# A change to a kernel

A Trainium2 kernel in raw Bass. Each change is traced through the code before it is run; then its result is given, and at the end why.

## The inputs

From the reference program:

~~~python
D_MODEL = 1024
BATCH = 1
SEQ = 512
DEPTH = 2
CHUNK = 64
N_MIXERS = 2
HEAD_SIZE = 64
N_HEADS = D_MODEL // HEAD_SIZE
D_FF = 4 * D_MODEL
CONV_WIDTH = 3
D_DECAY_LORA = 64
D_AAA_LORA = 64
D_MV_LORA = 32
D_GATE_LORA = 160
N_CONV_LAYERS = (DEPTH + 1) // 2
N_RWKV_LAYERS = DEPTH // 2
N_VRES = max(N_RWKV_LAYERS - 1, 0)
N_MOD = 6
NORM_EPS = 1e-6
GN_EPS = 64e-5
N_A_LAYERS = DEPTH // 2
N_B_LAYERS = DEPTH - N_A_LAYERS
GDN_HEADS = 8
GDN_DK = 128
GDN_DV = 128
GDN_KDIM = GDN_HEADS * GDN_DK
GDN_VDIM = GDN_HEADS * GDN_DV
QKV_DIM = 2 * GDN_KDIM + GDN_VDIM
GDN_PROJ_DIM = QKV_DIM + GDN_VDIM + 2 * GDN_HEADS
CONV_WIDTH_2 = 4
SB_HEADS = 8
SB_DH = D_MODEL // SB_HEADS
SB_DIM = SB_HEADS * SB_DH
Q_BLOCK = 128
D_FF_2 = -(-8 * D_MODEL // (3 * 256)) * 256
EPS = 1e-6
_drawn_inputs = setup_inputs
def setup_inputs(seed=0):
    out = dict(first_inputs(seed))
    for name, value in second_inputs(seed + 1).items():
        if name != "x":
            out[name + "_2"] = value
    return out
def setup_inputs(seed=0):
    import zlib
    import numpy as np
    out = dict(_drawn_inputs(seed))
    spreads = {}
    factors = {'rw_w1': 8.0,
     'rw_w2': 8.0,
     'rw_a0': 7.363,
     'rw_a1': 7.137,
     'rw_a2': 7.176,
     'rw_k_k': 2.97,
     'rw_ln_w': 7.011,
     'rw_ln_b': 8.0,
     'attn_norm_2': 5.245,
     'ffn_norm_2': 5.213,
     'gdn_o_gain_2': 8.0,
     'kv_norm_2': 24.507,
     'k_gain_2': 24.186,
     'sb_q_gain_2': 23.656}
    for name, (base, spread) in spreads.items():
        noise = np.random.default_rng([zlib.crc32(name.encode()), seed]).standard_normal(out[name].shape)
        drawn = base * np.exp(spread * noise) if base else spread * noise
        out[name] = __import__('jax').numpy.asarray(drawn.astype(out[name].dtype))
    for name, factor in factors.items():
        out[name] = (out[name] * factor).astype(out[name].dtype)
    return out
~~~

## The kernel

This version passes the check below. Parts that the changes do not touch are left out, as marked.

~~~python
from contextlib import ExitStack
import numpy as np
import concourse.bass as bass
from concourse import mybir
from concourse.alu_op_type import AluOpType as ALU
F32 = mybir.dt.float32
F32R = mybir.dt.float32r
ACT = mybir.ActivationFunctionType
SCRATCH = 4096
P = 128
T = 512
KT = 8
D = 1024
COLS = {}
def _cols():
    at = 0
    for name, n in [("c", 8), ("norm_g", 32), ("final_g", 8), ("ada_b", 96), ("conv_w", 24), ("mu", 48),
                    ("w0", 8), ("a0", 8), ("k_k", 8), ("k_a", 8), ("r_k", 8), ("ln_w", 8), ("ln_b", 8),
                    ("attn_norm", 16), ("ffn_norm", 16), ("kv_norm", 8), ("gconv", 96),
                    ("o_gain", 1), ("k_gain", 1), ("q_gain", 1), ("a_log", 1), ("dt_bias", 1)]:
        COLS[name] = (at, n)
        at += n
    return at
NCOL = _cols()
TAB = {}
NMAIN = 7 * P + 67
def tables():
    i = np.arange(P)[:, None]
    j = np.arange(P)[None, :]
    parts = []
    def put(name, a):
        TAB[name] = (sum(x.shape[1] for x in parts), a.shape[1])
        parts.append(np.ascontiguousarray(np.broadcast_to(a, (P, a.shape[1])), dtype=np.float32))
# ... lines 34 to 42 stand in the diff
    r, j = i % 64, j[:, :64]
    for n in range(1, 6):
        m = 1 << n
        put(f"lw{n}", (r // (2 * m) == j // (2 * m)) & (r % (2 * m) >= m) & (j % (2 * m) < m))
    put("up", (r // 2 == j // 2) & (r < j))
    put("gwm", np.concatenate([(r <= j), -1.0 * (r < j)], axis=1))
    return np.concatenate(parts, axis=1)
NTAB = tables().shape[1]
NSCAN = NTAB - NMAIN
STREAM = {
    "cin": (12, 8, 256), "cout": (4, 8, 256), "m1": (32, 8, 256), "m2": (32, 16, 128),
    "lwa": (1, 8, 256), "lg": (1, 8, 160), "rkv": (12, 8, 256), "wo": (4, 8, 256),
    "gab": (1, 8, 128), "gin": (16, 8, 256), "gout": (4, 8, 256), "kv": (8, 8, 256), "sq": (4, 8, 256),
# ... lines 56 to 91 left out
    def up(self, *step):
        self.n += 1
        if not self.final and step in self.value:
            raise ValueError(f"{self.handle.name} {step} counted twice")
        if self.final and self.value.get(step) != self.n:
            raise ValueError(f"{self.handle.name} {step} counted otherwise")
        self.value[step] = self.n
        return self.handle, 1
    def at(self, *step):
        return self.handle, (self.value[step] if self.final else 1)
class Ring:
    def __init__(self, tiles):
        self.tiles, self.n, self.held = tiles, 0, set()
        self.last, self.turn = [None] * len(tiles), {}
    def use(self, key, tally, *step, hold=False):
        while self.n % len(self.tiles) in self.held:
            self.n += 1
        i = self.n % len(self.tiles)
        self.n += 1
        if hold:
            self.held.add(i)
        if key in self.turn:
            raise ValueError(f"{key} planned twice")
        self.turn[key] = (i, self.last[i], tally)
        self.last[i] = (tally, step)
    def let_go(self, key):
        self.held.discard(self.turn[key][0])
    def tile(self, key):
        return self.tiles[self.turn[key][0]]
    def free(self, key):
        _, last, tally = self.turn[key]
        return last[0].at(*last[1]) if last else (tally.handle, 0)
class Nothing:
    def then_inc(self, sem, n):
        return self
# ... lines 127 to 133 left out
    def wait_ge(self, sem, value):
        pass
# ... lines 136 to 138 left out
    def wait_ge(self, sem, value):
        if self.reached.get(sem.name, 0) < value:
            self.reached[sem.name] = value
            self.e.wait_ge(sem, value)
# ... lines 143 to 161 left out
def build(nc, x, cols, crow, tab, w, lo2, out):
    ctx = ExitStack()
    with ctx:
        at = [SCRATCH + 128]
        def place(name, shape, dt, off=None):
            size = 4 * int(np.prod(shape[1:]))
            if off is None:
                off = at[0]
                at[0] += (size + 31) // 32 * 32
            return nc.alloc_sbuf_tensor_at(name, shape, dt, offset=off)
# ... lines 172 to 175 left out
        w_at = at[0]
# ... lines 177 to 179 left out
        ar_at = at[0]
        at[0] += 67648
        GH = place("GH", [P, 16, T], F32R, ar_at)
        GL = place("GL", [P, 16, T], F32R, ar_at + 32768)
# ... lines 184 to 191 left out
        SM = place("SM", [P, 64], F32)
# ... lines 193 to 195 left out
        W0 = place("W0", [P, 16, D], F32, ar_at)
        HX = place("HX", [P, KT, T], F32, hh_at + 16384)
        CSIL = EX[:, 0:KT]
        U = place("U", [P, 2, T + 2], F32, ar_at + 32768 + 16384)
        CV = place("CV", [P, 2, T], F32, ar_at + 32768 + 16384 + 8192)
# ... lines 201 to 208 left out
        def tb(name, rows=slice(0, P)):
            a, n = TAB[name]
            return TB[rows, a:a + n]
# ... lines 212 to 214 left out
        PS = [ctx.enter_context(nc.psum_tensor(f"ps{i}", [P, 512], F32)) for i in range(8)]
        def semaphore(name):
            return ctx.enter_context(nc.semaphore(name))
# ... lines 218 to 227 left out
        scan_mm, gdn_mm, att_mm = tally("scan_summed"), tally("gdn_summed"), tally("att_summed")
        hi, half, out_act = tally("weight_high"), tally("input_high"), tally("out_activated")
        norm_act, square = tally("norm_activated"), tally("squared")
        scan_act, gdn_act, att_act = tally("scan_activated"), tally("gdn_activated"), tally("att_activated")
        lo, ada = tally("weight_low"), tally("modulation_summed")
        norm_vec, out_vec, res = tally("norm_vector"), tally("out_vector"), tally("residual_added")
        scan_vec, gdn_vec, att_vec = tally("scan_vector"), tally("gdn_vector"), tally("att_vector")
# ... lines 235 to 244 left out
        J = {"conv_in": runs("cin", 0, 12), "conv_out": runs("cout", 0, 4), "r": runs("rkv", 0, 4),
             "k": runs("rkv", 4, 4), "v": runs("rkv", 8, 4), "wo": runs("wo", 0, 4), "ab": runs("gab", 0, 1),
             "gout": runs("gout", 0, 4), "kk": runs("kv", 0, 4), "vv": runs("kv", 4, 4), "qq": runs("sq", 0, 4),
# ... lines 248 to 257 left out
        for tag, js in J.items():
            for n, j in enumerate(js):
# ... lines 260 to 262 left out
                elif tag == "vv":
# ... lines 264 to 277 left out
        big, sml, tmp = Ring(PS[0:4]), Ring(PS[4:8]), Ring([TMP[:, 0, :], TMP[:, 1, :]])
# ... lines 279 to 291 left out
        def scalar_high(e, j):
# ... lines 293 to 295 left out
            e.wait_ge(*(scaled.at("rest") if sched[pos][0] == "lwa" else landed(pos)))
# ... lines 297 to 322 left out
        def vector_scale(e, pos):
# ... lines 324 to 332 left out
            e.tensor_tensor(tile[:, :, 0:P], tile[:, :, 0:P], tile[:, :, P:2 * P],
                            ALU.subtract).then_inc(*scaled.up("rest"))
# ... lines 335 to 338 left out
        def modulation(e, f, tile, before):
# ... lines 340 to 342 left out
            e.tensor_tensor_reduce(out=ADA[:, 2 * d:2 * d + 2, :], in0=tile, in1=CROW[:, :].rearrange("p (a b) -> p a b", a=2),
                                   scale=1.0, scalar=col("ada_b", f), op0=ALU.mult, op1=ALU.add,
# ... lines 345 to 369 left out
        def scalar_square(e, tag, k):
            for t in squares_of(tag):
                scale = 1.0
                if t == "attn0":
                    scale = SM[:, 56 + k:57 + k]
# ... lines 375 to 377 left out
                e.activation(tmp.tile(("square", t, k)) if k else sums_of(t)[:, :], X[:, k, :], ACT.Square,
                             scale=scale).then_inc(*square.up(t, k))
# ... lines 380 to 389 left out
        def scalar_both(e):
# ... lines 391 to 394 left out
            e.activation(SM[:, 48:56], SM[:, 48:56], ACT.Exp, scale=-0.5).then_inc(*norm_act.up("both", "exp"))
        def vector_both(e):
# ... lines 397 to 403 left out
            e.wait_ge(*norm_act.at("both", "exp"))
# ... lines 405 to 410 left out
            e.tensor_tensor(t, t, r, ALU.mult).then_inc(*norm_vec.up("both", "rstd"))
            e.wait_ge(*norm_vec.at("both", "rstd"))
# ... lines 413 to 429 left out
        def scalar_rsqrt(e, into, ps, scale, eps, step, *key):
            n = into.shape[0]
            e.activation(into, ps, ACT.Ln, scale=scale, bias=eps_col(eps)[0:n]).then_inc(*step.up(*key, "ln"))
            e.wait_ge(*step.at(*key, "ln"))
            e.activation(into, into, ACT.Exp, scale=-0.5).then_inc(*step.up(*key, "exp"))
        def vector_rsqrt(e, into, also, ps, scale, eps, step, *key):
# ... lines 436 to 441 left out
            e.scalar_tensor_tensor(out=into, in0=also, scalar=1.5, in1=into, op0=ALU.add,
                                   op1=ALU.mult).then_inc(*step.up(*key, "rstd"))
# ... lines 444 to 447 left out
        def vector_rms(e, tag, eps=1e-6):
            e.wait_ge(*norm_act.at(tag, "exp"))
# ... lines 450 to 458 left out
        def vector_split(e, tag, gcol, bcol, of=None, ks=range(KT)):
            def low(k):
                e.wait_ge(*half.at(tag, k))
                t = tmp.tile(("split", tag, k))
                if bcol:
                    e.scalar_tensor_tensor(out=HL[:, k, :], in0=t, scalar=bcol(k), in1=HH[:, k, :].bitcast(F32),
                                           op0=ALU.add, op1=ALU.subtract).then_inc(*norm_vec.up(tag, "lo", k))
                else:
                    e.tensor_tensor(HL[:, k, :], t, HH[:, k, :].bitcast(F32),
                                    ALU.subtract).then_inc(*norm_vec.up(tag, "lo", k))
            e.wait_ge(s_cols, 16)
            e.wait_ge(*norm_vec.at(of or tag, "rstd"))
# ... lines 471 to 480 left out
        def scalar_split(e, tag, bcol, free, of=None, ks=range(KT)):
# ... lines 482 to 516 left out
        def tensor_dense(e, tag, H, L, high, low, after=None, hooked=True, begun=(0,), norm=None, first=0):
# ... lines 518 to 555 left out
        def vector_low_input(e, tag, k):
            e.wait_ge(*half.at(tag, k))
            e.scalar_tensor_tensor(out=HL[:, k, :], in0=X[:, k, :], scalar=UNSCALED[tag](k),
                                   in1=HH[:, k, :].bitcast(F32), op0=ALU.mult,
                                   op1=ALU.subtract).then_inc(*norm_vec.up(tag, "lo", k))
# ... lines 561 to 582 left out
        def scalar_high_input(e, tag, k, free):
            e.wait_ge(*free)
            e.activation(HH[:, k, :], X[:, k, :], ACT.Identity, scale=UNSCALED[tag](k)).then_inc(*half.up(tag, k))
# ... lines 586 to 630 left out
        def scalar_conv(e):
# ... lines 632 to 656 left out
            for n, j in enumerate(J["conv_in"]):
                scalar_take(e, ("take", j))
                for m in (2 * n, 2 * n + 1):
# ... lines 660 to 665 left out
                    elif m % 6 in (4, 5):
                        e.wait_ge(*out_vec.at("y", m))
                        e.wait_ge(*norm_mm.at("shift", KT - 1))
                        e.activation(GH[:, k, :], CV[:, m % 2, :], ACT.Identity).then_inc(*out_act.up("conv_hi", k))
# ... lines 670 to 675 left out
        def vector_first_low(e, k):
            e.wait_ge(*half.at("conv", k))
            e.wait_ge(*norm_act.at("shift", k))
            e.scalar_tensor_tensor(out=HL[:, k, :], in0=tmp.tile(("split", "conv", k)), scalar=modcol(0, 0, k),
                                   in1=HH[:, k, :].bitcast(F32), op0=ALU.add,
                                   op1=ALU.subtract).then_inc(*norm_vec.up("conv", "lo", k))
        def vector_conv(e):
# ... lines 683 to 690 left out
            e.wait_ge(*norm_vec.at("conv", "rstd"))
# ... lines 692 to 707 left out
            for n, j in enumerate(J["conv_in"]):
                vector_take(e, ("take", j))
                for m in (2 * n, 2 * n + 1):
# ... lines 711 to 731 left out
                    elif m % 6 in (4, 5):
# ... lines 733 to 736 left out
                        e.tensor_tensor(GL[:, k, :], CV[:, f, :], GH[:, k, :].bitcast(F32),
                                        ALU.subtract).then_inc(*out_vec.up("conv_lo", k))
# ... lines 739 to 756 left out
        def scalar_up(e, tag, before):
            for n, j in enumerate(J[tag]):
                scalar_take(e, ("take", j))
                for m in (2 * n, 2 * n + 1):
# ... lines 761 to 768 left out
                    e.activation(GH[:, m, :], t, ACT.Identity).then_inc(*out_act.up(tag, "high", m))
        def vector_up(e, tag):
            for n, j in enumerate(J[tag]):
                vector_take(e, ("take", j))
                for m in (2 * n, 2 * n + 1):
                    e.wait_ge(*out_act.at(tag, "high", m))
                    e.tensor_tensor(GL[:, m, :], tmp.tile((tag, m)), GH[:, m, :].bitcast(F32),
                                    ALU.subtract).then_inc(*out_vec.up(tag, m))
# ... lines 777 to 816 left out
        def scalar_gate(e, tag, before, norm):
            for n, j in enumerate(J[tag]):
# ... lines 819 to 826 left out
                e.activation(GH[:, n, :], t, ACT.Identity).then_inc(*out_act.up(tag, "high", n))
        def vector_gate(e, tag, norm):
            for n, j in enumerate(J[tag]):
                vector_take(e, ("take", j))
                if n == 0 and norm:
                    vector_rms(e, norm)
                    e.wait_ge(*norm_vec.at(norm, "rstd"))
# ... lines 834 to 845 left out
                e.tensor_tensor(GL[:, n, :], t, GH[:, n, :].bitcast(F32),
                                ALU.subtract).then_inc(*out_vec.up(tag, "low", n))
# ... lines 848 to 876 left out
        WA, GA, GB = ADA[:, 0, :], ADA[:, 1, :], GBT[:, :]
# ... lines 878 to 949 left out
        def scalar_lora(e, i):
            _, run, bank, fn, r0, r1 = LORAS[i]
            into = (WA, WA, GA, GB)[i]
            e.wait_ge(*mm.at(run, bank))
            e.activation(into[r0:r1, :], big.tile((run, bank))[r0:r1, :], fn).then_inc(*out_act.up("lora", i))
        def scalar_projections(e):
# ... lines 956 to 958 left out
            for k in range(KT):
# ... lines 960 to 964 left out
                e.activation(PH[:, k, :], HT[:, k, :], ACT.Identity).then_inc(*half.up("h", k))
# ... lines 966 to 985 left out
        def vector_mix(e, tag, n):
            def low(k):
# ... lines 988 to 990 left out
                e.tensor_tensor(HL[:, k, :], tmp.tile(("split", "mix" + tag, k)), HH[:, k, :].bitcast(F32),
                                ALU.subtract).then_inc(*norm_vec.up("mix" + tag, "lo", k))
# ... lines 993 to 1001 left out
        def vector_projections(e):
            vector_gain(e, "rwkv", 16, 1, 1, 24)
            vector_rms(e, "rwkv")
            e.wait_ge(*norm_vec.at("rwkv", "rstd"))
            def low(k):
                e.wait_ge(*half.at("h", k))
                e.tensor_tensor(PL[:, k, :], HT[:, k, :], PH[:, k, :].bitcast(F32),
                                ALU.subtract).then_inc(*norm_vec.up("h", "lo", k))
# ... lines 1010 to 1028 left out
        def pool_projections(e):
# ... lines 1030 to 1032 left out
            for k in range(KT):
                e.wait_ge(*half.at("ht", k))
                e.tensor_tensor(VV[:, k, :], HT[:, k, 0:T], HT[:, k, 1:T + 1],
                                ALU.subtract).then_inc(*scan_pool.up("diff", k))
# ... lines 1037 to 1226 left out
                o = e.matmul(prep_b.tile(("at", m))[rows(hh), 64 * c:64 * c + 64], RI[b][rows(hh), c, 128:192],
                             tb("idk", rows(hh)), start=True, stop=True)
# ... lines 1229 to 1260 left out
        def scalar_pre(e, m):
# ... lines 1262 to 1282 left out
            e.activation(DI, h64(T1), ACT.Exp, scale=-NE).then_inc(*scan_act.up("ep", m))
            e.activation(T3, T1, ACT.Exp, scale=NE).then_inc(*scan_act.up("em", m))
# ... lines 1285 to 1293 left out
            e.activation(RH[b][:, :, 64:128], h64(prep_b.tile(("at", m))[:, :]),
                         ACT.Copy).then_inc(*scan_act.up("at", m))
# ... lines 1296 to 1310 left out
        def vector_pre(e, m):
# ... lines 1312 to 1333 left out
            e.tensor_scalar(T0, T5, 1.0, col("k_a", m), ALU.subtract, ALU.mult).then_inc(*scan_vec.up("k1", m))
# ... lines 1335 to 1372 left out
            e.wait_ge(*scan_pool.at("masked", m, 1))
            e.tensor_tensor(TT[b][:, :, :], BG[b][:, :, 128:192], over(tb2("up"), 8),
                            ALU.mult).then_inc(*scan_vec.up("t00", m))
# ... lines 1376 to 1384 left out
        def pool_pre(e, m):
# ... lines 1386 to 1407 left out
            for g in range(2):
                e.wait_ge(*scan_vec.at("gb", m, g))
                e.tensor_tensor(BG[b][:, 4 * g:4 * g + 4, 64:192], BG[b][:, 4 * g:4 * g + 4, 64:192],
                                over(tb("rwm"), 4), ALU.mult).then_inc(*scan_pool.up("masked", m, g))
# ... lines 1412 to 1417 left out
            e.tensor_tensor(TT[b][:, :, :], TT[b][:, :, :], over(tb("idk"), 8), ALU.add).then_inc(*scan_pool.up("t0", m))
# ... lines 1419 to 1543 left out
        def scalar_post(e, m):
# ... lines 1545 to 1562 left out
            e.activation(HH[:, m, :], KK[:, m, :], ACT.Identity).then_inc(*scan_act.up("high", m))
            yield
        def vector_post(e, m):
# ... lines 1566 to 1593 left out
            e.wait_ge(*scan_act.at("tail", m, "exp"))
            vector_rsqrt(e, RS, RS2, SSQ, 1.0 / 64, 64e-5, scan_vec, "tail", m)
            e.wait_ge(*scan_vec.at("tail", m, "rstd"))
# ... lines 1597 to 1611 left out
            e.tensor_tensor(HL[:, m, :], y, HH[:, m, :].bitcast(F32), ALU.subtract).then_inc(*scan_vec.up("low", m))
# ... lines 1613 to 1661 left out
        def pool_rwkv(e):
            pool_projections(e)
            e.wait_ge(*norm_vec.at("mixv", "t", 7))
            e.memset(RM[:, :], 1.0).then_inc(*scan_pool.up("ones"))
            e.wait_ge(*scan_pool.at("ones"))
# ... lines 1667 to 2021 left out
        def scalar_head(e, h):
            S = SETS[h % 2]
            QK, VG, SQ, SK, WT, OT = S["qk"], S["v"], S["e"], S["w"], S["w"], S["e"]
# ... lines 2025 to 2040 left out
            e.activation(DD[:, :, :], DD[:, :, :], ACT.Exp).then_inc(*gdn_act.up("decays", h))
# ... lines 2042 to 2045 left out
            e.activation(tiny(h, 3), tiny(h, 3), ACT.Exp, scale=-0.5).then_inc(*gdn_act.up("norm", h, "exp"))
# ... lines 2047 to 2074 left out
            e.activation(tiny(h, 7), tiny(h, 7), ACT.Exp, scale=-0.5).then_inc(*gdn_act.up("o", h, "exp"))
# ... lines 2076 to 2078 left out
        def newton(e, into, also, of, *key):
            e.tensor_tensor(also, of, into, ALU.mult).then_inc(*gdn_vec.up(*key, "r"))
# ... lines 2081 to 2084 left out
            e.scalar_tensor_tensor(out=into, in0=also, scalar=1.5, in1=into, op0=ALU.add,
                                   op1=ALU.mult).then_inc(*gdn_vec.up(*key, "rstd"))
        def vector_head(e, h):
# ... lines 2088 to 2113 left out
            e.tensor_tensor(DD[:, :, :], DD[:, :, :], along(GCOL[:, :, h], 64),
                            ALU.subtract).then_inc(*gdn_vec.up("least", h))
# ... lines 2116 to 2130 left out
            e.wait_ge(*gdn_act.at("norm", h, "exp"))
            newton(e, nk, nk2, sk, "norm", h)
            e.wait_ge(*gdn_vec.at("norm", h, "rstd"))
            e.tensor_tensor(inv, sk, nk, ALU.mult).then_inc(*gdn_vec.up("inv", h))
            yield
            e.wait_ge(*gdn_pool.at("masked", h))
# ... lines 2137 to 2141 left out
            e.tensor_tensor(TTh[:, :, :], AL[:, :, 64:128], bc(tg2("up")), ALU.mult).then_inc(*gdn_vec.up("t00", h))
# ... lines 2143 to 2170 left out
            for c in range(8):
                c2, p = c // 2, c % 2
                if c:
                    e.wait_ge(*gdn_mm.at("ws", h, c))
                    e.tensor_tensor(XV[rows(p), c2, :], XV[rows(p), c2, :], gdn_b.tile(("ws", h, c))[rows(p), 0:P],
                                    ALU.subtract).then_inc(*gdn_vec.up("vn", h, c))
# ... lines 2177 to 2196 left out
            e.wait_ge(*gdn_act.at("o", h, "exp"))
            newton(e, f, f2, qs, "o", h)
            e.wait_ge(*gdn_vec.at("o", h, "rstd"))
# ... lines 2200 to 2207 left out
        def pool_head(e, h):
# ... lines 2209 to 2215 left out
            e.tensor_tensor(EE[:, :].rearrange("p (c m t) -> p c m t", c=4, m=2),
                            DD[:, :, None, :].broadcast_to((P, 4, 2, 64)),
                            tg2("gwm").rearrange("p (m t) -> p m t", m=2)[:, None, :, :].broadcast_to((P, 4, 2, 64)),
                            ALU.mult).then_inc(*gdn_pool.up("masked", h))
            yield
            e.wait_ge(*gdn_vec.at("t00", h))
            e.tensor_tensor(TTh[:, :, :], TTh[:, :, :], bc(tb("idk")), ALU.add).then_inc(*gdn_pool.up("t0", h))
# ... lines 2223 to 2236 left out
        def tensor_gdn(e):
# ... lines 2238 to 2247 left out
            for c in range(4):
                e.transpose(sml.tile(("betas",))[:, 8 * c:8 * c + 8], GG[32:40, P * c:P * c + P],
                            tb("ident")[32:40, 32:40])
            for c in range(4):
                e.transpose(ps[:, 8 * c:8 * c + 8], GG[0:8, P * c:P * c + P], tb("ident")[0:8, 0:8])
            ends = GG[0:8, :].rearrange("r (c t) -> r c t", t=64)[:, :, 63]
            for h in range(8):
                o = e.matmul(ps[:, 64 + 8 * h:72 + 8 * h], tb("ident")[0:8, h:h + 1].broadcast_to((8, P)), ends,
# ... lines 2256 to 2262 left out
        def scalar_out(e, k):
            e.wait_ge(*mm.at("gin7", 3))
            e.wait_ge(*gdn_vec.at("of", k))
            e.activation(HH[:, k, :], OF[:, k, :], ACT.Identity).then_inc(*half.up("o", k))
            yield
        def scalar_gdn(e):
# ... lines 2269 to 2276 left out
            e.activation(t[0:8, :], E1[0:8, :], ACT.Abs).then_inc(*gdn_act.up("abs"))
            e.wait_ge(*gdn_act.at("abs"))
            e.activation(t[0:8, :], t[0:8, :], ACT.Exp, scale=-1.0).then_inc(*gdn_act.up("exp"))
            e.wait_ge(*gdn_act.at("exp"))
            e.activation(t[0:8, :], t[0:8, :], ACT.Ln, bias=1.0).then_inc(*gdn_act.up("ln"))
            e.activation(GC[0:8, 192:193], col("a_log")[0:8], ACT.Exp).then_inc(*gdn_act.up("a"))
# ... lines 2283 to 2287 left out
            e.activation(GC[:, 128:160], GC[:, 0:32], ACT.Exp).then_inc(*gdn_act.up("eg"))
            e.activation(GC[:, 160:192], GC[:, 160:192], ACT.Exp).then_inc(*gdn_act.up("ek"))
            e.activation(GC[:, 64:128], GC[:, 64:128], ACT.Exp).then_inc(*gdn_act.up("egl"))
# ... lines 2291 to 2295 left out
        def vector_out(e, k):
            e.wait_ge(*half.at("o", k))
            e.tensor_tensor(HL[:, k, :], OF[:, k, :], HH[:, k, :].bitcast(F32),
                            ALU.subtract).then_inc(*norm_vec.up("o", "lo", k))
            yield
        def vector_gdn(e):
# ... lines 2302 to 2315 left out
            for c in range(8):
                cs = slice(64 * c, 64 * c + 64)
                o = e.tensor_tensor_scan(GG[0:8, cs], tb("ones")[0:8, 0:64], t[0:8, cs], 0.0, ALU.mult, ALU.add)
            o.then_inc(*gdn_vec.up("decay cum"))
            vector_rms(e, "final")
            e.wait_ge(*norm_vec.at("final", "rstd"))
# ... lines 2322 to 2332 left out
            for p in range(2):
                o = e.tensor_tensor(GEK[rows(p)], ends[rows(p), p], GCOL[rows(p)], ALU.subtract)
# ... lines 2335 to 2340 left out
            vector_settle(e, "gdn")
            vector_residual(e, "gout", None, 0, 0, "ffn0")
        def pool_gdn(e):
            e.wait_ge(*mm.at("down11", 7))
            e.memset(UU[:, :, 0:3], 0.0).then_inc(*gdn_pool.up("pad"))
            for b in range(2):
                o = e.memset(SETS[b]["s"][:, 0, :], 0.0)
            o.then_inc(*gdn_pool.up("zero"))
            in_turn(GDN, {"project": no_steps, "head": lambda h: pool_head(e, h), "low": no_steps,
                          "split": no_steps, "gout": no_steps, "take": no_steps})
            pool_squares(e, "ffn0")
        KS = place("KS", [P, 8, T], F32, ar_at)
        VT = place("VT", [P, 4, D], F32, ar_at + 16384)
# ... lines 2354 to 2365 stand in the diff
        RCOL = MOD[:, 0:4]
        def plan_norm(tag, m):
            sml.use((tag, m), att_vec, tag, m, "sum")
            tmp.use((tag, m), att_vec, tag, m, "rstd")
        def plan_normed(tag):
            for n, j in enumerate(J[tag]):
                plan_take(j)
                for m in (2 * n, 2 * n + 1):
                    big.use((tag, m), att_vec, tag, "gain", m)
                    if m:
                        plan_norm(tag, m - 1)
        def plan_attend():
# ... lines 2378 to 2385 stand in the diff
            for n, j in enumerate(J["vv"]):
                plan_take(j)
                for i in range(4 * n, 4 * n + 4):
                    big.use(("vv", i), out_act, "vv", i)
                    if i == 0:
                        sml.use(("rcol",), att_vec, "rcol")
                    if i == 1:
                        plan_norm("kk", 7)
            plan_normed("qq")
            plan_norm("qq", 7)
            plan_upto("attend", number["so", 1])
            plan_attend()
            plan_residual("so", "ffn1")
        def tensor_norm(e, tag, m):
            e.wait_ge(*att_act.at(tag, "square", m))
            e.wait_ge(*sml.free((tag, m)))
            e.matmul(sml.tile((tag, m))[:, :], tb("ones"), SQ[:, m % 2, :], start=True,
                     stop=True).then_inc(*att_mm.up(tag, m))
        def scalar_norm(e, tag, m):
            e.table("natural_log_exp_and_others")
            into, s = SQ[:, m % 2, :], tmp.tile((tag, m))
            e.wait_ge(*att_vec.at(tag, m, "sum"))
            e.activation(into, s, ACT.Ln).then_inc(*att_act.up(tag, m, "ln"))
            e.wait_ge(*att_act.at(tag, m, "ln"))
            e.activation(into, into, ACT.Exp, scale=-0.5).then_inc(*att_act.up(tag, m, "exp"))
        def vector_norm_sum(e, tag, m):
            e.wait_ge(*att_mm.at(tag, m))
            e.wait_ge(*tmp.free((tag, m)))
            e.scalar_tensor_tensor(out=tmp.tile((tag, m)), in0=sml.tile((tag, m))[:, :], scalar=1.0 / P, in1=EX[:, :],
                                   op0=ALU.mult, op1=ALU.add).then_inc(*att_vec.up(tag, m, "sum"))
        def vector_norm(e, tag, m):
            into, rstd, s = NORMED[tag][0], SQ[:, m % 2, :], tmp.tile((tag, m))
            e.wait_ge(*att_act.at(tag, m, "exp"))
            e.tensor_tensor(s, s, rstd, ALU.mult).then_inc(*att_vec.up(tag, m, "r"))
            e.wait_ge(*att_vec.at(tag, m, "r"))
            e.scalar_tensor_tensor(out=s, in0=s, scalar=-0.5, in1=rstd, op0=ALU.mult,
                                   op1=ALU.mult).then_inc(*att_vec.up(tag, m, "s"))
            e.wait_ge(*att_vec.at(tag, m, "s"))
# ... lines 2424 to 2430 stand in the diff
                for m in (2 * n, 2 * n + 1):
                    if m == 1 and tag == "kk":
                        scalar_rms(e, "sb")
                    if m:
                        scalar_norm(e, tag, m - 1)
                    e.wait_ge(*mm.at(tag, m))
                    if m > 1:
                        e.wait_ge(*att_vec.at(tag, "normed", m - 2))
                    elif tag == "qq":
                        e.wait_ge(*att_vec.at("kk", "normed", 6 + m))
                    e.activation(SQ[:, m % 2, :], big.tile((tag, m))[:, :],
                                 ACT.Square).then_inc(*att_act.up(tag, "square", m))
        def vector_normed(e, tag):
            into, gain = NORMED[tag]
            for n, j in enumerate(J[tag]):
                vector_take(e, ("take", j))
                for m in (2 * n, 2 * n + 1):
                    if m == 1 and tag == "kk":
                        vector_rms(e, "sb")
                        e.wait_ge(*norm_vec.at("sb", "eps"))
                    if m:
                        vector_norm_sum(e, tag, m - 1)
                        vector_norm(e, tag, m - 1)
                    e.wait_ge(*att_act.at(tag, "square", m))
# ... lines 2455 to 2468 stand in the diff
                        e.wait_ge(*out_b.free(("o", h)))
                    e.matmul(out_b.tile(("o", h))[:, P * j:T], VT[:, j, P * h:P * h + P], ATT[h % 4][:, 0:T - P * j],
# ... lines 2471 to 2542 stand in the diff
                                        ALU.subtract).then_inc(*att_vec.up("low", h))
        def attended_high(k):
            return att_act.at("high", k)
        def attended_low(k):
            return att_vec.at("low", k)
        def tensor_sb(e):
            tensor_dense(e, "kk", HH, HL, split_high("kv"), split_low("kv"),
                         lambda m: tensor_norm(e, "kk", m - 1) if m else None, norm="sb")
            for n, j in enumerate(J["vv"]):
                wh, wl = halves(j)
                e.wait_ge(*lo.at(j))
                for i in range(4 * n, 4 * n + 4):
                    ps, ts = big.tile(("vv", i)), slice(P * (i % 4), P * (i % 4) + P)
                    e.wait_ge(*big.free(("vv", i)))
                    if i == 0:
                        e.wait_ge(*norm_vec.at("sb", "rstd"))
                        e.wait_ge(*sml.free(("rcol",)))
                        for q in range(4):
                            o = e.matmul(sml.tile(("rcol",))[:, q:q + 1], RST[:, P * q:P * q + P], tb("ident")[:, 0:1],
                                         start=True, stop=True)
                        o.then_inc(*att_mm.up("rcol"))
# ... lines 2564 to 2572 left out
            tensor_dense(e, "qq", HH, HL, split_high("attn1"), split_low("attn1"),
                         lambda m: tensor_norm(e, "qq", m - 1) if m else None)
            tensor_norm(e, "qq", 7)
            tensor_attend(e)
            tensor_dense(e, "so", HH, HL, attended_high, attended_low)
        def scalar_sb(e):
            scalar_normed(e, "kk")
            for n, j in enumerate(J["vv"]):
                scalar_take(e, ("take", j))
                for i in range(4 * n, 4 * n + 4):
# ... lines 2583 to 2588 left out
                    e.wait_ge(*att_vec.at("rcol"))
                    e.activation(VT[:, i % 4, 256 * n:256 * n + 256], big.tile(("vv", i))[:, 0:256], ACT.Identity,
                                 scale=RCOL[:, i % 4:i % 4 + 1]).then_inc(*out_act.up("vv", i))
            scalar_normed(e, "qq")
            scalar_norm(e, "qq", 7)
# ... lines 2594 to 2598 left out
        def vector_sb(e):
            vector_normed(e, "kk")
            for n, j in enumerate(J["vv"]):
                vector_take(e, ("take", j))
                if n == 0:
                    e.wait_ge(*att_mm.at("rcol"))
                    e.tensor_copy(RCOL, sml.tile(("rcol",))[:, 0:4]).then_inc(*att_vec.up("rcol"))
# ... lines 2606 to 2609 left out
            vector_normed(e, "qq")
            vector_norm_sum(e, "qq", 7)
            vector_norm(e, "qq", 7)
# ... lines 2613 to 2615 left out
        def pool_attend(e):
            for h, j in ATTEND:
                if 0 < j < 3:
                    w_ = T - P * j
                    L = LFT[h % 4]
                    e.wait_ge(*att_mm.at("rest", h, j))
                    if j == 1:
                        e.wait_ge(*att_pool.at("carried", h, 2))
                    e.tensor_tensor(L[:, OFF[j] + P:OFF[j] + w_], L[:, OFF[j] + P:OFF[j] + w_],
                                    L[:, OFF[j + 1]:OFF[j + 1] + w_ - P], ALU.add).then_inc(*att_pool.up("carried", h, j))
# ... lines 2626 to 2674 left out
        def sync_program(e):
# ... lines 2676 to 2683 left out
            for pos in range(3, len(sched)):
# ... lines 2685 to 2698 left out
                if sched[pos] == ("so", 2):
                    e.wait_ge(*att_vec.at("low", 7))
# ... lines 2701 to 2725 left out
def layout(inputs):
    def vec(a):
        return np.asarray(a).reshape(-1, P).T
    def chunks(a, c=256):
        a = np.asarray(a)
        k, n = a.shape
        return np.ascontiguousarray(a.reshape(k // P, P, n // c, c).transpose(2, 1, 0, 3)).reshape(n // c, P, -1)
    def rowpad(a):
        z = np.zeros((P, 1), np.float32)
        z[:a.shape[0], 0] = a
        return z
    g = {k: np.asarray(v) for k, v in inputs.items()}
# ... lines 2738 to 2746 left out
    packed = np.concatenate([cols[n] for n in COLS], axis=1).astype(np.float32, copy=False)
    ada = g["ada_w"].transpose(0, 2, 1).reshape(48, 2, P, D).transpose(0, 2, 1, 3).reshape(48, P, 2 * D).copy()
    ada[0:4] = g["ada_w"][0][:, 0:D].reshape(KT, P, 4, 2, P).transpose(2, 1, 3, 0, 4).reshape(4, P, 2 * D)
    def cat(*a):
        return np.concatenate(a, axis=0)
# ... lines 2752 to 2761 left out
    gab = np.concatenate([gin[:, n + 8:n + 16], gin[:, 0:24], gin[:, n:n + 8], gin[:, 0:88]], axis=1)
# ... lines 2763 to 2765 left out
    def gu(a):
        f = a.shape[1] // 2
        return chunks(np.concatenate([a[:, s + i * P:s + i * P + P] for i in range(22) for s in (0, f)], axis=1))
    def m2(a, n):
        return cat(*[chunks(a[i * n * P:(i + 1) * n * P], P) for i in range(2)])
    w = {
        "cin": chunks(np.concatenate(parts, axis=1)), "cout": chunks(g["conv_w_out"][0]),
        "m1": cat(*[chunks(a) for a in g["mlp_w1"]]), "m2": cat(*[m2(a, 16) for a in g["mlp_w2"]]),
        "lwa": chunks(np.concatenate([g["rw_w1"][0], g["rw_a1"][0]] * 2, axis=1)),
        "lg": chunks(g["rw_g1"][0], 160),
        "rkv": cat(*[chunks(a) for a in rkv]), "wo": chunks(g["rw_w_o"][0]),
        "gab": chunks(gab, 128), "gin": chunks(np.concatenate(heads, axis=1)), "gout": chunks(g["gdn_w_out_2"][0]),
# ... lines 2778 to 2781 left out
    lo2 = np.stack([cat(g["rw_w2"][0], g["rw_a2"][0]), g2[0:128], cat(g2[64:160], g2[128:160])], axis=1)
    return {
        "x": g["x"][0].T.reshape(KT, P, T).transpose(1, 0, 2), "cols": packed, "tab": tables(),
        "lo2": lo2, "crow": np.broadcast_to(g["c"].reshape(1, D), (P, D)), **{"w_" + k: v for k, v in w.items()},
    }
def kernel(**inputs):
# ... lines 2788 to 2790 left out
    arrays = {k: np.ascontiguousarray(v) for k, v in layout(inputs).items()}
    t = {k: nc.dram_tensor(k, v.shape, F32, kind="ExternalInput").ap() for k, v in arrays.items()}
    out = nc.dram_tensor("out", (P, KT, T), F32, kind="ExternalOutput").ap()
    build(nc, t["x"], t["cols"], t["crow"], t["tab"], {k: t["w_" + k] for k in STREAM}, t["lo2"], out)
# ... lines 2795 to 2797 left out
~~~

## The check

Each version is built for the chip and then run in the instruction-level simulator with its race detector on. The run must end, and the outputs must be finite and agree with the reference within bounds. A version can fail by a data race, a semaphore race, a deadlock, NaN or inf, wrong values, a read of memory that it has not written, or a refusal by the build. The simulator fills memory that was never written with NaN and refuses most reads of bytes that still belong to an earlier tile.

## Change 1, to the kernel above

~~~diff
--- before.py
+++ after.py
@@ -34,9 +34,9 @@
     put("ones", np.ones((P, P)))
     put("ident", (i == j))
     put("bones", (i // 64 == j // 64))
-    put("tri", (i >= j))
+    put("ntri", -1.0 * (i >= j))
     put("sup", (i < j))
-    put("supi", (i <= j))
+    put("nones", -np.ones((P, P)))
     put("rwm", np.concatenate([(i % 64 <= j[:, :64]), (i % 64 < j[:, :64])], axis=1))
     put("idk", np.concatenate([np.eye(64), np.eye(64)], axis=0))
     put("eps", np.array([[1e-6, 64e-5, 1e-12]]))
@@ -2354,12 +2354,11 @@
         QS = place("QS", [P, 8, T], F32, ar_at + 32768)
         SQ = place("SQ", [P, 2, T], F32, ar_at + 49152)
         LFT = [place(f"LF{b}", [P, 1280], F32, (w_at, ar_at + 49152)[b % 2] + 5120 * (b // 2)) for b in range(4)]
-        ZST = [place(f"ZS{b}", [P, T], F32, (w_at, ar_at + 49152)[b % 2] + 10240 + 2048 * (b // 2)) for b in range(4)]
         ATT = [place(f"AT{b}", [P, T], F32, (w_at, ar_at + 49152)[b % 2] + 14336 + 2048 * (b // 2)) for b in range(4)]
         NORMED = {"kk": (KS, "k_gain"), "qq": (QS, "q_gain")}
         SCALE = P ** -0.5
         OFF = (0, 512, 896, 1152)
-        score_b, rest_b, out_b = Ring(PS[0:2]), Ring(PS[2:4]), Ring(PS[4:8])
+        score_b, out_b = Ring(PS[0:4]), Ring(PS[4:8])
         ATTEND = [(h + i, j) for h in (0, 4) for j in (3, 2, 1, 0) for i in range(4)]
         def unit(t):
             return [ATTEND[t]] if 0 <= t < len(ATTEND) else []
@@ -2378,8 +2377,7 @@
             for h, j in ATTEND:
                 if j == 3:
                     out_b.use(("o", h), att_vec, "low", h)
-                score_b.use(("z", h, j), att_act, "abs", h, j)
-                rest_b.use(("rest", h, j), att_vec, "log", h, j)
+                score_b.use(("z", h, j), att_act, "exp", h, j)
         def plan_sb():
             plan_rms("sb")
             plan_normed("kk")
@@ -2424,7 +2422,11 @@
             e.scalar_tensor_tensor(out=rstd, in0=s, scalar=1.5, in1=rstd, op0=ALU.add,
                                    op1=ALU.mult).then_inc(*att_vec.up(tag, m, "rstd"))
             e.wait_ge(*att_vec.at(tag, m, "rstd"))
-            e.tensor_tensor(into[:, m, :], into[:, m, :], rstd, ALU.mult).then_inc(*att_vec.up(tag, "normed", m))
+            if tag == "qq":
+                e.scalar_tensor_tensor(out=into[:, m, :], in0=into[:, m, :], scalar=SCALE, in1=rstd, op0=ALU.mult,
+                                       op1=ALU.mult).then_inc(*att_vec.up(tag, "normed", m))
+            else:
+                e.tensor_tensor(into[:, m, :], into[:, m, :], rstd, ALU.mult).then_inc(*att_vec.up(tag, "normed", m))
         def scalar_normed(e, tag):
             for n, j in enumerate(J[tag]):
                 scalar_take(e, ("take", j))
@@ -2455,14 +2457,14 @@
                     e.tensor_scalar(into[:, m, :], big.tile((tag, m))[:, :], col(gain), None,
                                     ALU.mult).then_inc(*att_vec.up(tag, "gain", m))
         def tensor_attend(e):
-            for t in range(-1, len(ATTEND) + 4):
+            for t in range(-1, len(ATTEND) + 3):
                 for h, j in unit(t + 1):
                     if j == 3:
                         e.wait_ge(*att_vec.at("qq", "normed", h))
                     e.wait_ge(*score_b.free(("z", h, j)))
                     e.matmul(score_b.tile(("z", h, j))[:, 0:T - P * j], KS[:, h, P * j:P * j + P], QS[:, h, P * j:T],
-                             start=True, stop=True).then_inc(*att_mm.up("z", h, j))
-                for h, j in unit(t - 4):
+                             start=True, stop=False, skip_group_check=True).then_inc(*att_mm.up("z", h, j))
+                for h, j in unit(t - 3):
                     e.wait_ge(*att_vec.at("weight", h, j))
                     if j == 3:
                         e.wait_ge(*out_act.at("vv", 15))
@@ -2471,72 +2473,57 @@
                              start=(j == 3), stop=(j == 0), skip_group_check=True).then_inc(*att_mm.up("o", h, j))
                 for h, j in unit(t - 1):
                     w_ = T - P * j
-                    pr = rest_b.tile(("rest", h, j))
-                    e.wait_ge(*rest_b.free(("rest", h, j)))
+                    ps = score_b.tile(("z", h, j))
                     e.wait_ge(*att_vec.at("fail", h, j))
-                    o = e.matmul(pr[:, 0:w_], tb("tri"), LFT[h % 4][:, OFF[j]:OFF[j] + w_], start=True, stop=(j == 3))
+                    o = e.matmul(ps[:, 0:w_], tb("ntri"), LFT[h % 4][:, OFF[j]:OFF[j] + w_], start=False,
+                                 stop=(j == 3), skip_group_check=True)
                     if j < 3:
                         if j < 2:
                             e.wait_ge(*att_pool.at("carried", h, j + 1))
-                        o = e.matmul(pr[:, P:w_], tb("ones"), LFT[h % 4][:, OFF[j + 1]:OFF[j + 1] + w_ - P],
-                                     start=False, stop=True)
+                        o = e.matmul(ps[:, P:w_], tb("nones"), LFT[h % 4][:, OFF[j + 1]:OFF[j + 1] + w_ - P],
+                                     start=False, stop=True, skip_group_check=True)
                     o.then_inc(*att_mm.up("rest", h, j))
         def scalar_attend(e):
             for t in range(len(ATTEND) + 5):
-                if t == 1:
-                    e.wait_ge(*att_vec.at("qq", "normed", 7))
-                for h, j in unit(t - 3):
-                    Aw = ATT[h % 4][:, 0:T - P * j]
-                    e.wait_ge(*att_vec.at("log", h, j))
-                    e.activation(Aw, Aw, ACT.Exp).then_inc(*att_act.up("exp", h, j))
+                for h, j in unit(t - 2):
+                    w_ = T - P * j
+                    e.wait_ge(*att_mm.at("rest", h, j))
+                    if j < 3:
+                        e.wait_ge(*att_mm.at("o", h, j + 1))
+                    elif h > 3:
+                        e.wait_ge(*att_mm.at("o", h - 4, 0))
+                    e.activation(ATT[h % 4][:, 0:w_], score_b.tile(("z", h, j))[:, 0:w_],
+                                 ACT.Exp).then_inc(*att_act.up("exp", h, j))
                 for h, j in unit(t):
                     w_ = T - P * j
-                    L, Z = LFT[h % 4][:, OFF[j]:OFF[j] + w_], ZST[h % 4][:, 0:w_]
-                    ps = score_b.tile(("z", h, j))
+                    L = LFT[h % 4][:, OFF[j]:OFF[j] + w_]
                     e.wait_ge(*att_mm.at("z", h, j))
-                    if j < 3:
-                        e.wait_ge(*att_vec.at("log", h, j + 1))
-                    elif h > 3:
-                        e.wait_ge(*att_vec.at("log", h - 4, 0))
-                    e.activation(Z, ps[:, 0:w_], ACT.Identity, scale=SCALE).then_inc(*att_act.up("z", h, j))
                     if h > 3:
                         e.wait_ge(*att_mm.at("rest", h - 4, 0))
-                    e.activation(L, ps[:, 0:w_], ACT.Abs, scale=SCALE).then_inc(*att_act.up("abs", h, j))
+                    e.activation(L, score_b.tile(("z", h, j))[:, 0:w_], ACT.Abs).then_inc(*att_act.up("abs", h, j))
                     e.wait_ge(*att_act.at("abs", h, j))
                     e.activation(L, L, ACT.Exp, scale=-1.0).then_inc(*att_act.up("abs exp", h, j))
                     e.wait_ge(*att_act.at("abs exp", h, j))
                     e.activation(L, L, ACT.Ln, bias=1.0).then_inc(*att_act.up("ln", h, j))
-                for h, j in unit(t - 5):
+                for h, j in unit(t - 4):
                     if j == 0:
                         e.wait_ge(*att_mm.at("o", h, 0))
                         e.activation(HH[:, h, :], out_b.tile(("o", h))[:, :], ACT.Copy).then_inc(*att_act.up("high", h))
         def vector_attend(e):
-            for t in range(len(ATTEND) + 6):
+            for t in range(len(ATTEND) + 5):
                 for h, j in unit(t - 1):
                     w_ = T - P * j
-                    L, Z = LFT[h % 4][:, OFF[j]:OFF[j] + w_], ZST[h % 4][:, 0:w_]
+                    L = LFT[h % 4][:, OFF[j]:OFF[j] + w_]
                     e.wait_ge(*att_act.at("ln", h, j))
-                    e.scalar_tensor_tensor(out=L, in0=Z, scalar=0.0, in1=L, op0=ALU.max,
+                    e.scalar_tensor_tensor(out=L, in0=score_b.tile(("z", h, j))[:, 0:w_], scalar=0.0, in1=L, op0=ALU.max,
                                            op1=ALU.add).then_inc(*att_vec.up("softplus", h, j))
                     e.wait_ge(*att_vec.at("softplus", h, j))
                     e.tensor_tensor(L[:, 0:P], L[:, 0:P], tb("sup"), ALU.mult).then_inc(*att_vec.up("fail", h, j))
-                    e.tensor_tensor(Z[:, 0:P], Z[:, 0:P], tb("sup"), ALU.mult).then_inc(*att_vec.up("masked", h, j))
                 for h, j in unit(t - 2):
-                    w_ = T - P * j
-                    e.wait_ge(*att_mm.at("rest", h, j))
-                    e.wait_ge(*att_vec.at("masked", h, j))
-                    if j < 3:
-                        e.wait_ge(*att_mm.at("o", h, j + 1))
-                    elif h > 3:
-                        e.wait_ge(*att_mm.at("o", h - 4, 0))
-                    e.scalar_tensor_tensor(out=ATT[h % 4][:, 0:w_], in0=rest_b.tile(("rest", h, j))[:, 0:w_],
-                                           scalar=-1.0, in1=ZST[h % 4][:, 0:w_], op0=ALU.mult,
-                                           op1=ALU.add).then_inc(*att_vec.up("log", h, j))
-                for h, j in unit(t - 3):
                     Aw = ATT[h % 4][:, 0:P]
                     e.wait_ge(*att_act.at("exp", h, j))
-                    e.tensor_tensor(Aw, Aw, tb("sup"), ALU.mult).then_inc(*att_vec.up("weight", h, j))
-                for h, j in unit(t - 6):
+                    e.tensor_tensor(Aw, Aw, tb("sup"), ALU.min).then_inc(*att_vec.up("weight", h, j))
+                for h, j in unit(t - 5):
                     if j == 0:
                         e.wait_ge(*att_act.at("high", h))
                         e.tensor_tensor(HL[:, h, :], out_b.tile(("o", h))[:, :], HH[:, h, :].bitcast(F32),
~~~

### Trace

1. Hunks in order.
 - `tables()`: "tri" becomes "ntri", "supi" becomes "nones", each P wide.
 - Buffers and rings: `ZST` removed; `score_b` grows from `PS[0:2]` to `PS[0:4]`; `rest_b` removed.
 - `plan_attend`: one `score_b` use per unit, released by `att_act` "exp".
 - `vector_norm`: "qq" is multiplied by SCALE.
 - `tensor_attend`: z opens a group, rest is added into the same bank; o moves from t-4 to t-3.
 - `scalar_attend`: exp at t-2 reads PSUM and writes `ATT`; the z copy and the t == 1 wait go; high at t-4.
 - `vector_attend`: softplus reads PSUM; "masked" and "log" go; the mask becomes `ALU.min`; low at t-5.

2. Table layout. `NMAIN = 7 * P + 67`: ones, ident, bones, ntri, sup, nones and rwm are seven P; idk 64 and eps 3 make 67. Offsets are unchanged. Printed uses of "tri" were only in the rewritten hunk. Unprinted regions are said to be untouched; a use there cannot be seen. Closed as far as the lines show.

3. Algebra. The matmul is lhsT.T @ rhs, so key j receives `-sum over i>=j` of L, and "nones" subtracts the total of the later block. The bank then holds z - rest, the old "log" except at the masked places, where z is no longer zeroed. SCALE now sits in QS, so Abs, max(z, 0) and the z term are all scaled once. For 0 < j < 3 the pool adds L of j+1 into L of j after `rest` (h, j), and the next block waits "carried", as before. `[:, P:w_]` and L[j+1] of width w_ - P match: for j = 0, 384 columns and OFF[1]=512 to 896.

4. Mask. Does `min` with sup equal multiplication? Where sup is 1 the weight is exp(z - softplus(z) - ...), at most 1 up to rounding, so min leaves it. Where sup is 0 the exponential is nonnegative and min gives 0. In masked places L is zero for every i>=j, so the exponent is plain z; with the large gains this may overflow to inf. min(inf, 0) is 0, where inf times 0 would have been NaN. An inf may therefore stand in ATT briefly; only columns 0:P hold masked places, and min covers exactly those before `weight` lets o read them. The gains' base values are not printed, so the overflow itself cannot be decided. The output stays finite.

5. PSUM bits. z has `start=True`, over 0:w_, alone in its bank. rest then has `start=False` on columns whose bits z set, so it adds. VectorE and ScalarE reads do not alter the bits, and the Trainium skill's PSUM page allows a synchronised read of a partial sum in mid-group. Each open group has its own bank among four, so no second start clears it. Columns 0:P for j<3 get no stop matmul, but `last_mm` has no effect, and the old rest group had the same shape. The checker carries `skip_group_check=True` on all three. Closed.

6. Order inside a bank for unit u: z → `att_mm.at("z")` → Abs → Exp → Ln with waits between them → "ln" → softplus → "fail" → ntri matmul → "rest" → Exp read → "exp" → reuse by unit u+4. PE writes only after both readers: "fail" follows "softplus" by its own wait, and "ln" follows "abs". No two engines meet in the bank.

7. First entry into the banks. `Ring.free` for a new ring waits for 0, so units 0 to 3 are not fenced against the qq tiles of `big` by it. PE reaches z(0) after `tensor_norm(e, "qq", 7)`, which waited for square 7. Scalar reaches square 7 after `scalar_norm` of 6, which waited for sum 6; on `att_vec` sum 6 comes after gain 6. So only gain 7 may still be reading. z(0) and z(1) go to PS0 and PS1, as in the old version. z(2) now goes to PS2 at t = 1, before rest(0); z(3) goes to PS3 at t = 2, after rest(0) waited "fail" of unit 0, whose count lies above gain 7.

8. So the question is whether qq 7 sits in PS2. kk 8, vv 16 and qq 8 tiles make 32, a multiple of four, so qq 7 is in PS3 if the ring enters this layer at slot 0. The earlier uses of `big` are left out. The passing version's unfenced z(0) and z(1) exclude PS0 and PS1 only. A start at slot 3 would put qq 7 in PS2 and race; nothing printed shows such a start. This stays open, with PS3 the natural case.

9. Removed wait `att_vec.at("qq", "normed", 7)` at t == 1. It guarded SQ at ar_at+49152, 4096 bytes, which `LFT[1]` overlays. Unit 1 (h=1, j=3) writes from byte 1152*4 = 4608, beyond SQ. Unit 5 (h=1, j=2) writes from 3584 and does overlap; z(5) is issued at t = 4, after rest(2) waited "fail" of unit 2, which lies above normed 7 on the same `att_vec` count. Unit 3 starts at 5120+4608. `ATT[1]` begins at 14336. Closed without the wait.

10. Reuse of `ATT` and L. Exp into `ATT[h % 4]` waits o of (h, j+1), or of (h-4, 0). Abs into L for h>3 waits rest of (h-4, 0), which itself waited "carried" 1. The weight wait is the last write before o reads `ATT`. These hold.

11. Deadlock, middle trip t = 20. PE: z(21) waits exp(17), Scalar trip 19; exp(17) needs rest(17), PE trip 18. o(17) waits weight(17), Vector trip 19. rest(19) waits fail(19), Vector trip 20, which needs ln(19), Scalar trip 19, which needs z(19), PE trip 18. Scalar trip 20: exp(18) needs rest(18), PE trip 19, and o(14), PE trip 17. Vector trip 20 ends with weight(18), Scalar trip 20. Nothing points forward in a cycle. At h>3, unit 16 needs rest(12), PE trip 13.

12. Last trips. PE t = 34 gives o(31); Scalar t = 35 gives high for unit 31, t = 33 exp(31); Vector t = 33 weight(31), t = 36 low(31). All ranges cover them. The later "so" matmuls follow o(31), hence all exp reads of PS0 to PS3.

13. Legality. softplus has one PSUM and one SBUF tensor; exp reads PSUM and writes SBUF; the PE writes fp32 to PSUM. No removed name ("log" and "masked" of `att_vec`, "rest_b", `ZST`) appears in a printed line that remains.

14. Forecast: a pass. The riskiest new access is z(2) into PS2 with no ring wait; it closes through gain 6 preceding square 7, provided qq 7 lies in PS3. Behind it stands a possible inf in masked weights, which `ALU.min` removes.

Verdict before the run: it passes the check (chance of passing: 71 in 100).

### Result

The version produced NaN or inf.

~~~text
NonfiniteError: dt.float32@ps0_set:[[512, 128], [1, 128]]_acted has 3908 nonfinite elements, 23.8525390625%
~~~

## Trying a fix

Step 4 found this overflow but trusted the later `ALU.min`. The message stops at the Exp output itself, read from `ps0_set` at width 128, a diagonal block, with 3908 nonfinite elements. Masked z must be zeroed in the bank before Exp, as the removed "masked" line did in `ZST`.

~~~diff
--- before.py
+++ after.py
@@ -2519,4 +2519,6 @@
                                            op1=ALU.add).then_inc(*att_vec.up("softplus", h, j))
                     e.wait_ge(*att_vec.at("softplus", h, j))
+                    ps = score_b.tile(("z", h, j))
+                    e.tensor_tensor(ps[:, 0:P], ps[:, 0:P], tb("sup"), ALU.mult).then_inc(*att_vec.up("masked", h, j))
                     e.tensor_tensor(L[:, 0:P], L[:, 0:P], tb("sup"), ALU.mult).then_inc(*att_vec.up("fail", h, j))
                 for h, j in unit(t - 2):
~~~

Masked scores become 0 and their L sums are 0, so Exp gives 1 there and `ALU.min` gives 0. The write follows "ln" and "softplus", and the count of "fail" includes it, so `ntri` follows. The new risk is a VectorE write inside an open group: it should leave the written-bits set, so the matmul still adds. The doubt over PS2 in step 8 also remains; a pass is the likelier end. Chance of passing: 82 in 100.

The patched version passed the check.

The run confirms that zeroing masked z before `ntri` keeps the Exp result finite, and that the simulator adds onto a bank that VectorE wrote in mid-group; the patched version was not run on a chip. The patch cures the overflow and keeps the `ZST` copy out. It gives up one thing: each unit again has the VectorE multiply by "sup" that the change had dropped, now on PSUM.

## Why change 1 failed

By the stated check NaN or inf fails a version, and the message shows that an activation's own result is tested, so inf may not appear even where a later mask removes it. Before the change, "masked" zeroed z in `ZST` ahead of "log" and `Exp`. By the code's arithmetic, `ALU.min` with 0 would turn inf into 0 before the output matmul, so likely only the checker objects; a chip was not run.

The trace in hindsight. Step 4 saw the overflow and then dismissed it: "An inf may therefore stand in ATT briefly" and "The output stays finite". It weighed only the final output, though an inf on the way counts too.

Step 4 also said that "the overflow itself cannot be decided" because the bases are not printed. The factors 24.186 and 23.656 multiply to about 572. With rms-normalised q and k of 128 elements, SCALE leaves z at about 11.3 times 572 times the cosine, times the bases. With bases near 1, many places likely pass 88.7, where fp32 `Exp` overflows. The change from `ALU.mult` to `ALU.min` is itself a sign that inf was expected.

Step 14 ranked this behind z(2) in PS2. That access is unchanged in the patched version, and the race detector reported nothing there. The slot at which `big` enters this layer, which step 8 leaves open, is set by left-out lines. Steps 9 and 10 hold on a recount. Step 11 has a slip: Vector trip 20 does not end with weight(18) but with "low" of head 3, since unit 15 is its `unit(t - 5)` and has j = 0. That waits for "high" of head 3, Scalar trip 19, so it closes no cycle.

To carry over. When a mask moves from before an exponential to after it, bound the exponent at the masked places using the input scales; where the check counts inf on the way, a later `min` does not save the run.
